# A change to a kernel

A Trainium2 kernel in raw Bass. Each change is traced through the code before it is run; then its result is given, and at the end why.

## The inputs

From the reference program:

~~~python
D_MODEL = 1024
BATCH = 1
SEQ = 256
DEPTH = 2
CTX_LEN = 256
GRID_W = 64
N_MIXERS = 2
N_HEADS = 16
N_KV_HEADS = 4
HEAD_DIM = D_MODEL // N_HEADS
KV_GROUP = N_HEADS // N_KV_HEADS
ROPE_PAIRS_PER_AXIS = HEAD_DIM // 4
ROPE_THETA = 10000.0
Q_BLOCK = 128
CONV_WIDTH = 31
CONV_PAD = CONV_WIDTH // 2
D_FF = (((8 * D_MODEL + 2) // 3 + 255) // 256) * 256
N_CONV_LAYERS = (DEPTH + N_MIXERS - 1) // N_MIXERS
N_ATTN_LAYERS = DEPTH // N_MIXERS
N_MOD = 6
EPS = 1e-6
HEAD_DIM_2 = 64
ROPE_DIMS = HEAD_DIM_2 // 4
ROPE_THETA_2 = 500000.0
CONV_W = 3
CONV_WIDTH_2 = 512
DIFF_HEADS = 4
DIFF_V_DIM = 2 * HEAD_DIM_2
NSA_HEADS = 8
NSA_GROUPS = 2
NSA_HPG = NSA_HEADS // NSA_GROUPS
CMP_BLOCK = 32
CMP_STRIDE = 16
SEL_BLOCK = 64
SEL_TOPK = 16
N_LOCAL_SEL = 2
WINDOW = 512
PHI_HIDDEN = 128
BRANCH_WIDTH = 512
N_BRANCHES = 3
D_FF_2 = 2816
ALPHA = (2 * DEPTH) ** 0.25
BETA = (8 * DEPTH) ** -0.25
LN_EPS = 1e-5
NEG = -1e30
BIG = 1e30
D_IN = sum(COL_SIZES)
def setup_inputs(seed=0):
    out = dict(first_inputs(seed))
    for name, value in second_inputs(seed + 1).items():
        if name != "x":
            out[name + "_2"] = value
    return out
def setup_inputs(seed=0):
    import zlib
    import numpy as np
    out = dict(_drawn_inputs(seed))
    spreads = {}
    factors = {'conv_b_pw1': 8.0,
     'conv_b_dw': 7.356,
     'conv_ln_b': 8.0,
     'conv_b_pw2': 6.771,
     'attn_q_g': 8.0,
     'attn_k_g': 8.0,
     'diff_subln_2': 8.0,
     'nsa_cmp_pos_2': 7.119,
     'ffn_conv_b_2': 6.073}
    for name, (base, spread) in spreads.items():
        noise = np.random.default_rng([zlib.crc32(name.encode()), seed]).standard_normal(out[name].shape)
        drawn = base * np.exp(spread * noise) if base else spread * noise
        out[name] = __import__('jax').numpy.asarray(drawn.astype(out[name].dtype))
    for name, factor in factors.items():
        out[name] = (out[name] * factor).astype(out[name].dtype)
    return out
~~~

## The kernel

This version passes the check below. Parts that the changes do not touch are left out, as marked.

~~~python
import numpy as np
from contextlib import ExitStack
import concourse.bass as bass
from concourse import mybir
F32 = mybir.dt.float32
F32R = mybir.dt.float32r
ACT = mybir.ActivationFunctionType
ALU = mybir.AluOpType
AX = mybir.AxisListType.X
D = 1024
T = 256
FT = 22
PIECE = 1024
NRAW = 7
# ... lines 15 to 21 left out
LAM_INIT = [0.8 - 0.6 * float(np.exp(-0.3 * l)) for l in range(2)]
CONVW = 31
PAD = 15
CONV_DVE = (0, 1, 2, 3)
CHUNK = 8
CHUNKS = [(i, min(CHUNK, CONVW - i)) for i in range(0, CONVW, CHUNK)]
# ... lines 28 to 38 stand in the diff
        for k in range(k0, k0 + kt):
            b.extend(("w", name, idx, k * 128, c0, 128, 128) for name, idx, c0 in tiles)
    def run(tiles, first, k0=0, kt=8, then=()):
        group(tiles[:first], k0, kt)
        mod(*then)
        for t in tiles[first:]:
            group([t], k0, kt)
    def cols(name, idx, c0, n, width):
# ... lines 47 to 53 stand in the diff
        for n in parts:
            run([(name, (l,), c0 + j * 128) for j in range(j0, j0 + n) for name, c0 in up], FIRST, then=() if j0 else then)
# ... lines 56 to 63 stand in the diff
    run([("attn_wk", (0,), m * 128) for m in range(2)], 2)
    cols("attn_wv", (0,), 0, 256, 256)
    mod("A")
    run([("attn_wq", (0,), m * 128) for m in range(8)], 1)
    mod("T0", "T1")
    run([("attn_wo", (0,), m * 128) for m in range(8)], FIRST)
    ffn(w13, "ffn_w2", 1, FFN1, ["G"])
    for l in range(2):
        def z(*tiles, first=1):
            run([("w_in_2", (l,), c0) for c0 in tiles], first)
        z(*[o + 128 * m for m in range(4) for o in (2048, 1536)], first=FIRST)
        cols("w_in_2", (l,), 2560, 512, 512)
        z(*[128 * m for m in (28, 29, 30, 32)])
        for kv in range(2):
            for k in range(16):
                b.append(("raw", "nsa_phi_w1_2", (l, kv), k * 128, 0, 128, 128))
# ... lines 80 to 84 left out
        for m in range(8):
            z(4376 + (16 + m) * 128)
            for br in range(3):
                group([("w_branch_2", (l, br), m * 128)], 0, 4)
        run([("w_o_2", (l,), m * 128) for m in range(8)], FIRST)
# ... lines 90 to 92 left out
    out, at = [], 0
# ... lines 94 to 100 left out
def vec_plan():
    off, at = {}, 0
    for name, n in (("c", 8), ("c_ctx", 8), ("b_mod", 96), ("norm_g", 64), ("conv_b_pw1", 16), ("conv_w_dw", 248),
# ... lines 104 to 115 left out
    off, at = {}, 0
# ... lines 117 to 126 left out
    def sig(self, name, *points):
        if name not in self.sems:
            self.sems[name] = self.make(name)
        self.value[name] = self.value.get(name, 0) + 1
        for p in points:
            assert not self.final or self.point[p] == (name, self.value[name]), p
            assert self.final or p not in self.point, p
            self.point[p] = (name, self.value[name])
        return self.sems[name]
    def on(self, *point):
        if not self.final:
            return None, 0
        name, v = self.point[point]
        return self.sems[name], v
# ... lines 141 to 145 left out
    def wait_ge(self, s, v):
        if s is not None and v > self.got.get(id(s), 0):
            self.e.wait_ge(s, v)
            self.got[id(s)] = v
# ... lines 150 to 157 left out
        self.ev, self.bufs, self.turn, self.held, self.until, self.before = ev, {}, {}, {}, {}, {}
# ... lines 159 to 180 left out
def build(nc, wstream, vecs_d, const_d, xin, out):
# ... lines 182 to 194 left out
    with ctx:
        def sb(name, shape, dt=F32):
            return ctx.enter_context(nc.sbuf_tensor(name, shape, dt))
        raw = sb("raw", [128, NRAW, PIECE])
# ... lines 199 to 206 left out
        MOD = sb("MOD", [128, 2, 48, 2])
        MA = sb("MA", [128, 2, 4, 2, 8])
# ... lines 209 to 227 left out
        sig, on, now = ev.sig, ev.on, ev.now
        s_raw = [ctx.enter_context(nc.semaphore(f"raw_landed{i}")) for i in range(NRAW)]
# ... lines 230 to 252 left out
        scratch(1, row=[0], sq=[1, 2, 3], acc=[4], t=[5, 6, 7], s=[8, 9, 10])
        scratch(2, hr=[1, 2, 3, 4, 7, 8], hq=[9, 10], wide=[5, 6])
        scratch(3, row=[0], p=[5, 6, 7, 8, 9, 10])
        scratch(4, row=[0], sq=[1, 2, 3], acc=[4], t=[5, 6, 7], s=[8, 9, 10])
# ... lines 257 to 268 left out
        def vec(name, i=0, n=1):
            return VEC[:, voff[name] + i:voff[name] + i + n]
        def mvec(l, which, s, k):
            return MOD[:, l, which * 8 + k, s:s + 1]
        def f32(ap):
            return ap.bitcast(F32)
        def H2(k):
# ... lines 276 to 297 left out
        cmp_v = MOD[0:15].rearrange("p a b c -> p (a b c)")[:, 0:128]
# ... lines 299 to 317 left out
        def sync(e):
            w = Seen(e)
            def load(dst, src, s):
                e.dma_start(dst, src).then_inc(s, 16)
            nv0, nc0 = voff["conv_b_pw1"], coff["ones"]
            load(VEC[:, 0:nv0], vecs_d[:, 0:nv0], s_vec)
            for p in range(npiece):
                if p >= NRAW:
                    if p - NRAW in israw:
# ... lines 327 to 337 stand in the diff
            for k in range(8):
                w.wait_ge(*on("x_out", k))
                load(out[k * 128:(k + 1) * 128, :], X[:, 0, k, :], s_out)
            e.wait_ge(s_out, 16 * 8)
        def tensor(e):
            w = Seen(e)
            queue = {raw_: [b for b in blocks if (b[4] == "raw") == raw_] for raw_ in (False, True)}
# ... lines 345 to 347 left out
            def block(kind):
                raw_ = kind == "raw"
                p, o, width, last, got = queue[raw_][at[raw_]]
                at[raw_] += 1
                assert got == kind, (got, kind, at)
                return p, o, last
            def bank(ring, key, *until):
# ... lines 355 to 361 stand in the diff
                        p, o, last = block("w")
                        hi, lo = (x[:, turn_of[p] % NPIECE, o:o + 128] for x in (whi, wlo))
                        turn_tag.setdefault(turn_of[p], key[0])
                        for key_ in keys:
                            tile_turn[key_] = turn_of[p]
                        xh, xl = src(k)
                        dst = got[ti][:, 0:n]
                        w.wait_ge(*on("lo", p))
                        for point in xon(k):
                            w.wait_ge(*on(*point))
                        e.matmul(dst, hi, xh, start=k == 0, stop=False)
                        e.matmul(dst, hi, xl, start=False, stop=False)
                        i = e.matmul(dst, lo, xh, start=False, stop=k == kt - 1)
# ... lines 375 to 382 stand in the diff
                got = [bank("pm", ("lin", key, s), *until(s)) for s in range(tiles)]
                for k in range(8):
                    p, o, last = block(kind)
                    hi, lo = (x[:, turn_of[p] % NPIECE, o:o + n] for x in (whi, wlo))
                    turn_tag.setdefault(turn_of[p], key)
# ... lines 388 to 390 left out
                    for point in xon(k):
                        w.wait_ge(*on(*point))
                    for s in range(tiles):
                        xa, xb = xh[:, s * 128:(s + 1) * 128], xl[:, s * 128:(s + 1) * 128]
                        e.matmul(got[s][:, 0:n], xa, hi, start=k == 0, stop=False)
                        e.matmul(got[s][:, 0:n], xb, hi, start=False, stop=False)
                        i = e.matmul(got[s][:, 0:n], xa, lo, start=False, stop=k == 7)
                        points = ([("wdone", p)] if last and s == tiles - 1 else []) + ([("lin", key, s)] if k == 7 else [])
# ... lines 399 to 408 stand in the diff
                    pieces.append(block("raw")[0])
                    block("raw")
                w.wait_ge(*landed(pieces[0]))
                w.wait_ge(*landed(pieces[1]))
                o = 2 * (MOST - 1 - m)
                last = m == n - 1 and half == 1
                for c in range(4):
                    p = pieces[c // 2]
                    i = e.matmul(dst[32 * c:32 * c + 32, :], csz[:, 4 * half + c, o:o + 32],
                                 raw[:, p % NRAW, (c % 2) * 512:(c % 2 + 1) * 512], start=m == half == 0, stop=last)
# ... lines 419 to 423 left out
            def feed(*names):
                pend.extend((name, m, half) for name in names for m in range(MODS[name][1]) for half in range(2))
            def bite(n):
                for name, m, half in pend[:n]:
                    mod_half(name, m, half)
                del pend[:n]
            def mod_tr(ring="pm"):
                for name in ends[:1]:
                    n = MODS[name][1]
                    t = slots.at(("row", name))
                    b = bank(ring, ("modtr", name), ("mods", name))
                    w.wait_ge(*con_in)
                    w.wait_ge(*on("row", name))
                    for j in range(4):
                        i = e.matmul(b[:, 2 * n * j:2 * n * (j + 1)], t[:, j * 128:(j + 1) * 128], con("blocks", 0, 2 * n),
                                     start=True, stop=True)
                    i.then_inc(sig("pe_mod", ("modtr", name)), 1)
                del ends[:1]
# ... lines 442 to 453 left out
            def acc_sums(S, n):
                bank("pst", ("stat", S), ("root", S))
# ... lines 456 to 460 left out
            def widen(S, n, *until, ring="pt", r=None):
                b = bank(ring, ("spread", S), *until)
                r = slots.at(("root", S))[:, 0:n // 4] if r is None else r
                w.wait_ge(*on("rec", S))
                for c in range(4):
                    i = e.matmul(b[:, c * n // 4:(c + 1) * n // 4], con("quad", c, c + 1).broadcast_to((128, 128)), r,
                                 start=True, stop=True)
                i.then_inc(sig("pe_stat", ("spread", S)), 1)
            def spread(S, n, until, root=None):
                b = bank("pt", ("spread", S), *until)
                col = slots.at(("root", S)) if root is None else root
                w.wait_ge(*on("rec", S))
                for c in range(n // 128):
                    i = e.matmul(b[:, c * 128:(c + 1) * 128], col[:, c:c + 1].broadcast_to((128, 128)), con("ident"),
                                 start=True, stop=True)
                i.then_inc(sig("pe_stat", ("spread", S)), 1)
            def residual(R, S, n):
                widen(S, n, ("rdone", R, 7))
            def x_sums(R, n):
                bank("pst", ("stat", R), ("root", R))
                for k in range(8):
                    w.wait_ge(*on("sq", R, k))
                    quarters(R, slots.at(("sq", R, k)), n, k == 0, k == 7, ("sums", R) if k == 7 else ("xsum", R, k))
                    bite(1)
# ... lines 485 to 498 stand in the diff
            def norm_sums(k, first, last):
                w.wait_ge(*on("fin", k))
                quarters("cz", Y[:, k * 512:(k + 1) * 512], 512, first, last, ("zsum", k))
                w.wait_ge(*on("sq", "cv", k))
                quarters("cv", slots.at(("sq", "cv", k)), 512, first, last, ("sums", "cv") if last else ("xsum", "cv", k))
# ... lines 504 to 506 left out
            for i_ in range(CONVW + 1):
                c, q = i_ // CHUNK, i_ % CHUNK
                w.wait_ge(*on("dg", c))
                if i_ == CONVW:
                    w.wait_ge(*on("shift"))
                dg = DG[:, c % 3, :, :, :]
                for ct in range(4):
                    for r in range(4):
                        rows = slice(32 * r, 32 * r + 32)
                        src = U[rows, 4 + ct, :, i_:i_ + T] if i_ < CONVW else two(slots.at("shift")[rows, :])
# ... lines 517 to 521 left out
                if i_ % 3 == 2 and i_ < 30:
                    bite(1)
                    if i_ == 29:
                        mod_tr("mods")
# ... lines 526 to 531 left out
                if i_ == 13:
                    w.wait_ge(*on("root", "cs"))
                    widen("cs", 512, ("shift",), ring="norm")
# ... lines 535 to 539 left out
            feed("N")
            norm_sums(2, False, False)
            norm_sums(3, False, False)
            bite(1)
            for k in range(4, 8):
                norm_sums(k, False, k == 7)
            bite(1)
# ... lines 547 to 550 left out
            bite(2)
            lin([("pw2", m) for m in range(FIRST)], 8, H2, 512, hx("cn"))
            mod_tr("pst")
            for m in range(FIRST, 8):
                lin([("pw2", m)], 8, H2, 512, hx("cn"))
            acc_sums("y0", 512)
            feed("F")
            bite(1)
# ... lines 559 to 561 left out
            def ffn(l, parts, n, S, Yk):
                src = H2 if n == 512 else H1
                j0 = 0
                for pi, cnt in enumerate(parts):
                    ups = [("up", l, j0 + j, s) for j in range(cnt) for s in range(2)]
                    lin(ups[:FIRST], 8, src, n, hx(S))
                    for u in ups[FIRST:]:
                        lin([u], 8, src, n, hx(S))
                    singles([("down", l, pi, m) for m in range(8)], FIRST, cnt, lambda k: hid(l, k, n), n,
# ... lines 571 to 574 left out
            feed("A")
            bite(1)
# ... lines 577 to 690 left out
            for l in range(2):
                DQ, DK, DV, NQ, KD, VD, YCh, YCl = MIX[l]
                xon = (lambda k: [("xp", k)]) if l == 0 else (lambda k: [("lnl", 0, 2, k)])
# ... lines 694 to 891 left out
                def centered(F, keys, kt, src, xo):
                    b = bank("pt", ("cq", l, F), ("cvar", l, F))
                    def squares(ms, first=False, last=False):
                        for m in ms:
                            t = slots.at(("csq", l, F, m))
                            w.wait_ge(*on("csq", l, F, m))
                            for c in range(2):
                                i_ = e.matmul(b[:, c:c + 1], t[:, c * 128:(c + 1) * 128], con("mean", 0, 1),
                                              start=first and m == 4 and c == 0, stop=last and m == 7 and c == 1)
                            i_.then_inc(sig("pe_stat", ("csum", l, F, m)), 1)
                    lin(keys[:4], kt, src, T, xo)
                    lin([keys[4]], kt, src, T, xo)
                    s = bank("pst", ("mean4", l, F), ("less4", l, F))
# ... lines 905 to 907 left out
                    lin([keys[5]], kt, src, T, xo)
                    lin([keys[6]], kt, src, T, xo)
                    squares((4, 0, 5, 1, 2), first=True)
                    lin([keys[7]], kt, src, T, xo)
# ... lines 912 to 922 left out
                for pi, cnt in enumerate(FFN1):
                    ups = [("up2", l, j0 + j, s) for j in range(cnt) for s in range(2)]
                    singles(ups, FIRST, 8, XS, T, lambda k: [("lnl", l, 1, k)])
# ... lines 926 to 928 left out
                    if pi == 0:
                        singles(keys, FIRST, cnt, src, T, xo)
# ... lines 931 to 934 left out
        def scalar(e):
# ... lines 936 to 938 left out
            def hi_to(key, ahead=None):
                for s in range(nxt[0], reach(key, ahead) + 1):
                    p = split_of[s]
                    w.wait_ge(*landed(p))
                    if s >= NPIECE:
                        w.wait_ge(*on("wdone", split_of[s - NPIECE]))
                    e.activation(whi[:, s % NPIECE, :], raw[:, p % NRAW, :], ACT.Copy).then_inc(sig("act_hi", ("hi", p)), 1)
                    nxt[0] = s + 1
            def buf(stage, ring, key, *until):
                for u in slots.take(stage, ring, key, *until):
# ... lines 949 to 953 left out
            def row(stage, name):
                t = buf(stage, "row", ("row", name), ("modtr", name))
                w.wait_ge(*on("modmm", name))
                e.activation(t, slots.at(("mod", name)), ACT.Copy).then_inc(sig("act_mod", ("row", name)), 1)
            def root(S, cols, until, eps="eps6"):
                t = buf(0, "root", ("root", S), until)
# ... lines 960 to 974 left out
                e.activation(shape(t), src, ACT.Square).then_inc(sig("act_sq", ("sq", S, k)), 1)
            def x_square(R, k, n):
                t = buf(1 if n == 512 else 4, "sq", ("sq", R, k), ("sums", R) if k == 7 else ("xsum", R, k))
                w.wait_ge(*on("x", R, k))
                src = X[:, 0:2, k, :] if n == 512 else X[:, 0, k, :]
# ... lines 980 to 987 stand in the diff
                                     bias=mvec(l, shift, s, k))
                i.then_inc(sig("act_x", ("xh", S, k)), 1)
            w.wait_ge(*vec_in)
            w.wait_ge(*on("zero"))
            e.activation(csz[:, :, 2 * MOST - 2:2 * MOST], vec("c", 0, 16).rearrange("p (s k) -> p k s", s=2), ACT.Silu).then_inc(
                sig("act_mod", ("sil",)), 1)
            preload(ACT.Sqrt)
            w.wait_ge(*x_in)
            for k in range(8):
# ... lines 997 to 1008 stand in the diff
                t = buf(1, "s", ("sg", j), ("ev", "pw1", 2 * j + 1))
                w.wait_ge(*on("lin", "pw1", 2 * j))
                e.activation(t, slots.at(("lin", "pw1", 2 * j)), ACT.Sigmoid, bias=vec("conv_b_pw1", 8 + j)).then_inc(
                    sig("act_ev", ("ev", "pw1", 2 * j)), 1)
                hi_to(("pw1", 2 * j + 1))
# ... lines 1014 to 1022 left out
            t = buf(1, "s", "shift", ("conv", 3), ("fin", 3))
            w.wait_ge(*on("spread", "cs"))
            e.activation(t, slots.at(("spread", "cs")), ACT.Copy).then_inc(sig("act_ev", ("shift",)), 1)
            conv_square(0)
            conv_square(1)
            hi_to(("pw1", 15), 1)
            row(1, "C")
            hi_to(("pw1", 15), 4)
# ... lines 1031 to 1038 left out
            for k in range(8):
                t = slots.at(("ct", k))
                w.wait_ge(*on("ct", k))
                e.activation(t, t, ACT.Silu, bias=vec("conv_ln_b", k), scale=vec("conv_ln_g", k)).then_inc(
                    sig("act_x", ("csl", k)), 1)
                w.wait_ge(*on("csl", k))
                e.activation(H2(k)[0], t, ACT.Copy).then_inc(sig("act_x", ("xh", "cn", k)), 1)
                if k == 1:
                    row(1, "N")
            for m in range(8):
# ... lines 1049 to 1053 left out
                e.activation(y, slots.at(("lin", "pw2", m)), ACT.Identity, bias=vec("conv_b_pw2", m)).then_inc(
# ... lines 1055 to 1057 left out
            def residual(R, S, n, name):
                root4(S, n)
                for k in range(8):
                    x_square(R, k, n)
                    if k == 5:
                        row(1 if n == 512 else 4, name)
                root4(R, n)
            residual("r0", "y0", 512, "F")
            preload(ACT.Silu)
            for k in range(8):
                modulated("n1", 0, 3, 2, k)
# ... lines 1069 to 1191 left out
            for l in range(2):
# ... lines 1193 to 1249 left out
                for n in range(11):
                    if n < 8:
                        nk = 128 * (n % 2 + 1)
                        p, sm = slots.at(("dp", l, n)), slots.at(("dsm", l, n))
                        for m in range(2):
                            w.wait_ge(*on("dneg", l, n, m))
                            pm = p[:, m * 256:m * 256 + nk]
# ... lines 1257 to 1278 left out
                    if 0 <= n - 2 < 8 and n % 2:
                        h = (n - 2) // 2
                        w.wait_ge(*on("dsum", l, h))
                        e.activation(dvar[:, 2 * h:2 * h + 2], slots.at(("dst", l, h))[:, 0:2], ACT.Copy).then_inc(
# ... lines 1283 to 1398 left out
                def centered(F, keys, then):
# ... lines 1400 to 1420 left out
                    for k in range(8):
                        t = slots.at(("lnt", l, F, k))
                        w.wait_ge(*on("lnt", l, F, k))
                        if l == 1 and F == 2:
                            e.activation(X[:, 0, k, :], t[:, 0:T], ACT.Identity, bias=vec(b, l * 8 + k)).then_inc(
                                sig("act_x", ("x_out", k), ("lnh", l, F, k)), 1)
                        else:
                            e.activation(XS(k)[0], t[:, 0:T], ACT.Identity, bias=vec(b, l * 8 + k)).then_inc(
# ... lines 1429 to 1431 left out
                for pi, cnt in enumerate(FFN1):
# ... lines 1433 to 1442 left out
                    for j in range(j0, j0 + cnt):
                        t = buf(st + 4, "cv", ("cv", l, j), ("fl", l, j))
                        for s in range(2):
# ... lines 1446 to 1449 left out
                            e.activation(t[:, s * T:(s + 1) * T], slots.at(("lin",) + key)[:, 0:T], ACT.Identity,
                                         scale=vec("ffn_conv_w_2", l * 132 + 88 + c), bias=vec("ffn_conv_b_2", l * 44 + c)).then_inc(
# ... lines 1452 to 1468 left out
        def vector(e):
            w = Seen(e)
            nxt = [0]
            def lo_to(key, ahead=None):
                for s in range(nxt[0], reach(key, ahead) + 1):
                    nxt[0] = s + 1
                    if on_pool(s):
                        continue
                    p = split_of[s]
                    i = s % NPIECE
                    w.wait_ge(*on("hi", p))
                    e.tensor_tensor(wlo[:, i, :], raw[:, p % NRAW, :], f32(whi[:, i, :]), ALU.subtract).then_inc(
                        sig("dve_lo", ("lo", p)), 1)
            def buf(stage, ring, key, *until):
                for u in slots.take(stage, ring, key, *until):
# ... lines 1484 to 1489 left out
            def acc_add(S, k, n):
# ... lines 1491 to 1495 left out
                e.tensor_tensor(acc, acc, slots.at(("sq", S, k))[:, 0:n], ALU.add).then_inc(sig("dve_acc", *points), 1)
            def rec(S, cols):
                t = slots.at(("root", S))[:, 0:cols]
                w.wait_ge(*on("root", S))
                e.reciprocal(t, t).then_inc(sig("dve_rec", ("rec", S)), 1)
            def rec4(S, n):
                t = slots.at(("root", S))[:, 0:n // 4]
# ... lines 1503 to 1527 stand in the diff
                    for s in range(segs):
                        c = slice(k * 512 + s * T, k * 512 + (s + 1) * T)
                        i = e.scalar_tensor_tensor(out=Hl[:, c], in0=t[:, s * T:(s + 1) * T], scalar=mvec(l, shift, s, k),
                                                   in1=f32(Hh[:, c]), op0=ALU.add, op1=ALU.subtract)
                    i.then_inc(sig("dve_x", ("xl", S, k)), 1)
                for k in range(8):
                    t = buf(stage, "t", ("mt", S, k), ("xl", S, k))
                    w.wait_ge(*on("spread", R))
                    if R != "x0":
                        w.wait_ge(*on("x", R, k))
                    for s in range(segs):
                        i = e.scalar_tensor_tensor(out=t[:, s * T:(s + 1) * T], in0=X[:, s, k, :], scalar=MA[:, l, slot, s, k:k + 1],
                                                   in1=r[:, s * T:(s + 1) * T], op0=ALU.mult, op1=ALU.mult)
# ... lines 1541 to 1548 stand in the diff
                n = segs * T
                stage = 1 if segs == 2 else 4
                r = slots.at(("spread", S))
                rec4(S, n)
                w.wait_ge(*on("ma", l, slot))
                def add(k):
                    t = slots.at(("rt", R, k))
                    xs = X[:, 0:2, k, :] if segs == 2 else X[:, 0, k, :]
                    w.wait_ge(*on("rt", R, k))
                    e.tensor_tensor(xs, xs, two(t) if segs == 2 else t[:, 0:T], ALU.add).then_inc(sig("dve_x", ("x", R, k)), 1)
                def low(k):
                    w.wait_ge(*on("xph", k))
                    e.tensor_tensor(XS(k)[1], X[:, 0, k, :], f32(XS(k)[0]), ALU.subtract).then_inc(sig("dve_x", ("xp", k)), 1)
                for k in range(8):
                    t = buf(stage, "t", ("rt", R, k), ("x", R, k))
                    w.wait_ge(*on("spread", S))
                    for s in range(segs):
                        i = e.scalar_tensor_tensor(out=t[:, s * T:(s + 1) * T], in0=Y[:, k * 512 + s * T:k * 512 + (s + 1) * T],
                                                   scalar=MA[:, l, slot, s, k:k + 1], in1=r[:, s * T:(s + 1) * T],
                                                   op0=ALU.mult, op1=ALU.mult)
                    i.then_inc(sig("dve_x", ("rt", R, k), *([("rdone", R, 7)] if k == 7 else [])), 1)
                    if pool:
                        if k % 2:
                            add(k - 1)
                    else:
                        if k:
                            add(k - 1)
                        if k > 1:
                            low(k - 2)
                if pool:
                    rec4(R, n)
                else:
                    add(7)
                    low(6)
                    low(7)
# ... lines 1584 to 1594 stand in the diff
            def tap(n=1):
                for k, i in taps[:n]:
                    y = two(Y[:, k * 512:(k + 1) * 512])
                    u = U[:, k, :, i:i + T]
                    wt = vec("conv_w_dw", i * 8 + k)
                    points = [("tap", k, i)] + ([("cv", k)] if i == CONVW - 1 else [])
                    if i == 0:
                        w.wait_ge(*on("u", k))
                        c = e.tensor_scalar(y, u, wt, vec("conv_b_dw", k), ALU.mult, ALU.add)
                    else:
                        w.wait_ge(*on("tap", k, i - 1))
                        c = e.scalar_tensor_tensor(out=y, in0=u, scalar=wt, in1=y, op0=ALU.mult, op1=ALU.add)
                    c.then_inc(sig("dve_conv", *points), 1)
                del taps[:n]
            for j in range(8):
                lo_to(("pw1", 2 * j))
# ... lines 1611 to 1613 left out
                w.wait_ge(*on("ev", "pw1", 2 * j))
                w.wait_ge(*on("lin", "pw1", 2 * j + 1))
                e.scalar_tensor_tensor(out=U[:, j, :, PAD:PAD + T], in0=two(slots.at(("lin", "pw1", 2 * j + 1))),
                                       scalar=vec("conv_b_pw1", j), in1=two(t), op0=ALU.add, op1=ALU.mult).then_inc(
                    sig("dve_u", ("u", j), ("ev", "pw1", 2 * j + 1)), 1)
                lo_to(("pw1", 2 * j + 1))
                if j >= 2:
                    tap(5)
            def shift(k):
                y = Y[:, k * 512:(k + 1) * 512]
                w.wait_ge(*on("shift"))
                w.wait_ge(*on("cv", k))
                e.tensor_tensor(y, y, slots.at("shift"), ALU.subtract).then_inc(sig("dve_y", ("fin", k)), 1)
            tap(32)
            shift(0)
            shift(1)
            tap(len(taps))
            shift(2)
            shift(3)
            lo_to(("pw1", 15), 2)
            mod_add("C")
            for r in range(4):
                w.wait_ge(*on("conv", r))
                e.tensor_scalar(Y[:, (4 + r) * 512:(5 + r) * 512], slots.at(("conv", r)), vec("conv_b_dw", 4 + r), None,
                                ALU.add).then_inc(sig("dve_y", ("fin", 4 + r)), 1)
            mod_scale(0, 1, 2, 1, 0.0)
            lo_to(("pw1", 15), 4)
# ... lines 1641 to 1649 left out
            def conv_lo(k):
                w.wait_ge(*on("xh", "cn", k))
                e.tensor_tensor(H2(k)[1], slots.at(("ct", k)), f32(H2(k)[0]), ALU.subtract).then_inc(sig("dve_x", ("xl", "cn", k)), 1)
# ... lines 1653 to 1665 left out
            for m in range(8):
# ... lines 1667 to 1669 left out
                if m == 5:
                    mod_add("N")
                    mod_scale(0, 2, 4, 2, 1.0)
            residual("r0", "y0", 0, 1, 2)
            mod_add("F")
            modulated("n1", "r0", 0, 2, 3, 2)
            def ffn(l, parts, n, Yk):
                j0 = 0
                for pi, cnt in enumerate(parts):
                    def low(j):
                        hi, lo = hid(l, j - j0, n)
                        w.wait_ge(*on("hidh", l, j))
                        e.tensor_tensor(lo, slots.at(("fs", l, j))[:, 0:n], f32(hi), ALU.subtract).then_inc(
                            sig("dve_hid", ("hidl", l, j)), 1)
# ... lines 1684 to 1689 left out
                        e.tensor_tensor(t, slots.at(("lin", "up", l, j, 1))[:, 0:n], t, ALU.mult).then_inc(
                            sig("dve_hid", ("fm", l, j), ("ev", "up", l, j, 1)), 1)
# ... lines 1692 to 1695 left out
                    for m in range(8):
                        lo_to(("down", l, pi, m))
                        if pi:
# ... lines 1699 to 1701 left out
                            e.tensor_tensor(y, slots.at(("lin", "down", l, pi, m))[:, 0:n], y, ALU.add).then_inc(
# ... lines 1703 to 1728 left out
            def rope(key, dst, src, cs, sn, done):
# ... lines 1730 to 1732 left out
                e.tensor_tensor(dst, src, con(cs), ALU.mult).then_inc(sig("dve_rope", ("rcos", key)), 1)
                w.wait_ge(*on("rcos", key))
                e.tensor_tensor(dst, dst, t, ALU.add).then_inc(sig("dve_rope", done), 1)
# ... lines 1736 to 1776 left out
            def lam_end(l):
# ... lines 1778 to 1783 left out
                e.tensor_scalar(SM[:, o + 7:o + 8], SM[:, o + 6:o + 7], LAM_INIT[l], None, ALU.add).then_inc(
# ... lines 1785 to 1827 left out
            for l in range(2):
# ... lines 1829 to 1845 left out
                def compress(kv, src):
# ... lines 1847 to 1857 left out
                    e.tensor_tensor(kb3, kb3, pos, ALU.add).then_inc(sig("dve_cmp", ("kbp", l, kv)), 1)
# ... lines 1859 to 1868 left out
                def early(i):
                    what = EARLY[i]
                    if what[0] == "values":
                        key = f"val{l}"
                        lo_to((key,))
                        for s in range(2):
                            w.wait_ge(*on("vda", l, s))
                            e.tensor_scalar(gate3[:, s, :], gate3[:, s, :], 0.5, 0.5, ALU.mult, ALU.add).then_inc(
# ... lines 1877 to 1884 left out
                def masked(b, n, qt, p, mx, mask_point, neg_point):
                    mask = con("causal", 128, 256) if qt == 0 else con("causal")
                    e.tensor_tensor_reduce(p, b, mask, 1.0, 0.0, ALU.add, ALU.max, mx[:, 0:1]).then_inc(
# ... lines 1888 to 1914 left out
                def ya(j):
# ... lines 1916 to 1922 left out
                    e.tensor_tensor(a, slots.at(("lin", "ya", l, j, 1))[:, 0:T], a, ALU.mult).then_inc(
                        sig("dve_ya", ("ev", "ya", l, j, 1)), 1)
# ... lines 1925 to 1927 left out
                    e.scalar_tensor_tensor(out=c[:, 1:T], in0=a[:, 0:T - 1], scalar=wt[1], in1=c[:, 1:T], op0=ALU.mult,
                                           op1=ALU.add).then_inc(sig("dve_ya"), 1)
                    w.wait_ge(*now("dve_ya"))
                    e.scalar_tensor_tensor(out=c[:, 2:T], in0=a[:, 0:T - 2], scalar=wt[0], in1=c[:, 2:T], op0=ALU.mult,
                                           op1=ALU.add).then_inc(sig("dve_ya"), 1)
# ... lines 1933 to 1935 left out
                    e.tensor_tensor(a, slots.at(("lin", "ya", l, j, 2))[:, 0:T], c, ALU.mult).then_inc(
                        sig("dve_ya", ("ev", "ya", l, j, 2)), 1)
# ... lines 1938 to 1946 left out
                def c_first(qt):
# ... lines 1948 to 1951 left out
                    for par in range(2):
                        e.tensor_tensor(s3[:, par:8:2, :], slots.at(("cs", l, qt, par))[:, 0:60].rearrange("p (h n) -> p h n", h=4),
                                        con("cmpadd", qt * 15, qt * 15 + 15).rearrange("p (o n) -> p o n", o=1).broadcast_to((128, 4, 15)),
                                        ALU.add).then_inc(sig("dve_cmp", ("cadd", l, qt, par)), 1)
# ... lines 1956 to 1960 left out
                def c_second(qt):
# ... lines 1962 to 1965 left out
                    e.tensor_reduce(rr[:, 8:16], s3, AX, ALU.add).then_inc(sig("dve_cmp"), 1)
# ... lines 1967 to 2042 left out
                for m in range(8):
# ... lines 2044 to 2046 left out
                    for br in range(3):
# ... lines 2048 to 2059 left out
                        e.scalar_tensor_tensor(out=t2 if br else mg, in0=gt, scalar=1.0, in1=slots.at(("lin",) + key)[:, 0:T],
                                               op0=ALU.add, op1=ALU.mult).then_inc(sig("dve_y", ("ev",) + key), 1)
                        if br:
                            w.wait_ge(*on("ev", *key))
                            e.tensor_tensor(mg, mg, t2, ALU.add).then_inc(sig("dve_y", ("mgadd" if br == 1 else "mg", l, m)), 1)
# ... lines 2065 to 2068 left out
                def centered(F, keys, then):
# ... lines 2070 to 2075 left out
                    def tile(m):
                        w.wait_ge(*on("lin", *keys[m]))
                        w.wait_ge(*on("pre", l, F, m))
                        e.tensor_tensor(ysl(m), slots.at(("lin",) + keys[m])[:, 0:T], ysl(m), ALU.add).then_inc(
# ... lines 2080 to 2120 left out
                    e.tensor_tensor(ds, ds, ysl(7), ALU.add).then_inc(sig("dve_y", ("ldsum", l, F)), 1)
# ... lines 2122 to 2138 left out
                    def low(k):
                        w.wait_ge(*on("lnh", l, F, k))
                        e.scalar_tensor_tensor(out=XS(k)[1], in0=slots.at(("lnt", l, F, k))[:, 0:T], scalar=vec(bn, l * 8 + k),
                                               in1=f32(XS(k)[0]), op0=ALU.add, op1=ALU.subtract).then_inc(
                            sig("dve_x", ("lnl", l, F, k)), 1)
# ... lines 2144 to 2160 left out
                for pi, cnt in enumerate(FFN1):
# ... lines 2162 to 2166 left out
                    def low(j):
                        w.wait_ge(*on("fh", l, j))
                        e.tensor_tensor(FH[l][1][:, j - j0, :], slots.at(("cv", l, j))[:, T:2 * T], f32(FH[l][0][:, j - j0, :]),
                                        ALU.subtract).then_inc(sig("dve_hid", ("fl", l, j)), 1)
                    for j in range(j0, j0 + cnt):
                        t = slots.at(("cv", l, j))
                        for s in range(2):
# ... lines 2174 to 2179 left out
                            e.scalar_tensor_tensor(out=cv[:, 1:T], in0=bk[:, 0:T - 1], scalar=vec("ffn_conv_w_2", c + 44),
                                                   in1=cv[:, 1:T], op0=ALU.mult, op1=ALU.add).then_inc(sig("dve_hid", ("cv1", l, j, s)), 1)
                            w.wait_ge(*on("cv1", l, j, s))
                            e.scalar_tensor_tensor(out=cv[:, 2:T], in0=bk[:, 0:T - 2], scalar=vec("ffn_conv_w_2", c),
                                                   in1=cv[:, 2:T], op0=ALU.mult, op1=ALU.add).then_inc(
# ... lines 2185 to 2194 left out
                    if pi == 0:
                        for m in range(8):
                            lo_to(keys[m])
                            w.wait_ge(*on("lin", *keys[m]))
                            e.scalar_tensor_tensor(out=Y[:, m * T:(m + 1) * T], in0=X[:, 0, m, :], scalar=ALPHA,
                                                   in1=slots.at(("lin",) + keys[m])[:, 0:T], op0=ALU.mult, op1=ALU.add).then_inc(
# ... lines 2201 to 2205 left out
        def gpsimd(e):
            w = Seen(e)
            nxt = [0]
            def lo_to(key, ahead=None):
                for s in range(nxt[0], reach(key, ahead) + 1):
                    nxt[0] = s + 1
                    if not on_pool(s):
                        continue
                    p = split_of[s]
                    i = s % NPIECE
                    w.wait_ge(*on("hi", p))
                    e.tensor_tensor(wlo[:, i, :], raw[:, p % NRAW, :], f32(whi[:, i, :]), ALU.subtract).then_inc(
                        sig("pool_lo", ("lo", p)), 1)
            def residual(R, segs):
                for k in (1, 3, 5, 7):
                    t = slots.at(("rt", R, k))
                    xs = X[:, 0:2, k, :] if segs == 2 else X[:, 0, k, :]
                    w.wait_ge(*on("rt", R, k))
                    e.tensor_tensor(xs, xs, two(t) if segs == 2 else t[:, 0:T], ALU.add).then_inc(sig("pool_x", ("x", R, k)), 1)
# ... lines 2225 to 2255 left out
            for l in range(2):
                st = 10 + 10 * l
                lo_to(("mb", l, 7, 2), 0)
                def centered(F, keys):
# ... lines 2260 to 2268 left out
                    e.tensor_tensor(ds, ysl(4), ysl(5), ALU.add).then_inc(sig("pool_ds", ("ds5", l, F)), 1)
                    w.wait_ge(*on("ds5", l, F))
                    w.wait_ge(*on("cent", l, F, 6))
                    e.tensor_tensor(ds, ds, ysl(6), ALU.add).then_inc(sig("pool_ds", ("ds6", l, F)), 1)
# ... lines 2273 to 2276 left out
                    for k in range(8):
                        w.wait_ge(*on("lnt", l, F, k))
                        e.tensor_tensor(X[:, 0, k, :], slots.at(("lnt", l, F, k))[:, 0:T],
                                        vec(b, l * 8 + k).broadcast_to((128, T)), ALU.add).then_inc(
# ... lines 2281 to 2376 left out
def stream_array(a):
    plan, total = stream_plan()
    w = np.zeros((total // PIECE, 128, PIECE), np.float32)
    for at, (kind, name, idx, r0, c0, n, width) in plan:
        dst = w[at // PIECE, :, at % PIECE:at % PIECE + n]
        src = np.asarray(a[name])[idx]
# ... lines 2383 to 2411 left out
~~~

## The check

Each version is built for the chip and then run in the instruction-level simulator with its race detector on. The run must end, and the outputs must be finite and agree with the reference within bounds. A version can fail by a data race, a semaphore race, a deadlock, NaN or inf, wrong values, a read of memory that it has not written, or a refusal by the build. The simulator fills memory that was never written with NaN and refuses most reads of bytes that still belong to an earlier tile.

## Change 1, to the kernel above

~~~diff
--- before.py
+++ after.py
@@ -28,11 +28,14 @@
 FFN0 = [8, 7, 7]
 FFN1 = [11, 11]
 FIRST = 4
-MODS = {"S": (0, 4), "C": (4, 4), "N": (8, 2), "F": (10, 3), "A": (13, 3), "T0": (16, 4), "T1": (20, 2),
-        "G": (22, 2)}
+MODS = {"S0": (0, 2, 2), "S1": (1, 2, 2), "C": (4, 4, 1), "N": (8, 2, 1), "F": (10, 3, 1), "A": (13, 3, 1),
+        "T0": (16, 4, 1), "T1": (20, 2, 1), "G": (22, 2, 1)}
 MOST = 4
 EARLY = [("kc",), ("vc",), ("kdup", 0), ("kdup", 1), ("hidden",), ("values",), ("nq", 0), ("nq", 1), ("nq", 2), ("nq", 3)]
 LATE = [("ya", j) for j in range(4)] + [("gate", m) for m in range(16)]
+def mod_groups(name):
+    g0, n, by = MODS[name]
+    return range(g0, g0 + n * by, by)
 def stream_blocks():
     b = []
     def group(tiles, k0=0, kt=8):
@@ -47,7 +50,7 @@
         b.extend(("w", name, idx, k * 128, c0, n, width) for k in range(8))
     def mod(*names):
         for name in names:
-            for g in range(MODS[name][0], sum(MODS[name])):
+            for g in mod_groups(name):
                 b.extend(("raw", "w_mod", (g // 12,), k * 128, g % 12 * 512, 512, 512) for k in range(8))
     def ffn(up, down, l, parts, then=()):
         j0 = 0
@@ -56,8 +59,13 @@
             run([(down, (l,), m * 128) for m in range(8)], FIRST, j0, n)
             j0 += n
     w13 = (("ffn_w1", 0), ("ffn_w3", 0))
-    mod("S")
-    run([("conv_w_pw1", (0,), (o + j) * 128) for j in range(8) for o in (8, 0)], FIRST)
+    pw1 = [("conv_w_pw1", (0,), (o + j) * 128) for j in range(8) for o in (8, 0)]
+    mod("S0")
+    group(pw1[:FIRST], 0, 4)
+    mod("S1")
+    group(pw1[:FIRST], 4, 4)
+    for t in pw1[FIRST:]:
+        group([t])
     mod("C")
     run([("conv_w_pw2", (0,), m * 128) for m in range(8)], FIRST, then=["N"])
     ffn(w13, "ffn_w2", 0, FFN0, ["F"])
@@ -327,11 +335,11 @@
                         w.wait_ge(*on("wdone", p - NRAW))
                     else:
                         w.wait_ge(*on("lo", p - NRAW))
-                load(raw[:, p % NRAW, :], wstream[p], s_raw[p % NRAW])
-                if p == 2:
+                if p == 1:
                     load(CON[:, 0:nc0], const_d[:, 0:nc0], s_con)
                     for seg in range(2):
                         load(X[:, seg, :, :], xin[seg], s_x)
+                load(raw[:, p % NRAW, :], wstream[p], s_raw[p % NRAW])
                 if p == 20:
                     load(CON[:, nc0:], const_d[:, nc0:], s_rest)
                     load(VEC[:, nv0:], vecs_d[:, nv0:], s_rest)
@@ -355,7 +363,7 @@
                 for u in slots.take(part[0], ring, key, *until):
                     w.wait_ge(*u)
                 return slots.at(key)
-            def lin(keys, kt, src, n, xon, until=None):
+            def lin(keys, kt, src, n, xon, until=None, between=lambda k: None):
                 got = [bank("pm", ("lin",) + key, *(until(key) if until else [("ev",) + key])) for key in keys]
                 for k in range(kt):
                     for ti, key in enumerate(keys):
@@ -375,8 +383,9 @@
                         points = ([("wdone", p)] if last else []) + ([("lin",) + key] if k == kt - 1 else [])
                         if points:
                             i.then_inc(sig("pe_lin", *points), 1)
-            def singles(keys, first, *a, **k):
-                lin(keys[:first], *a, **k)
+                    between(k)
+            def singles(keys, first, *a, between=lambda k: None, **k):
+                lin(keys[:first], *a, between=between, **k)
                 for key in keys[first:]:
                     lin([key], *a, **k)
             def lin_tok(key, kind, n, tiles, src, xon, until):
@@ -399,10 +408,10 @@
                         if points:
                             i.then_inc(sig("pe_lin", *points), 1)
             def mod_half(name, m, half):
-                first, n = MODS[name]
+                n = MODS[name][1]
                 if m == half == 0:
                     w.wait_ge(*on("sil"))
-                    bank("pst" if name[0] == "T" else "pm", ("mod", name), ("row", name))
+                    bank("pst" if name[0] == "T" or name == "S1" else "pm", ("mod", name), ("row", name))
                 dst = slots.at(("mod", name))
                 pieces = []
                 for q in range(2):
@@ -485,14 +494,18 @@
                 mod_tr()
             def hx(S):
                 return lambda k: [("xh", S, k), ("xl", S, k)]
-            feed("S")
-            bite(4)
+            feed("S0", "S1")
+            bite(3)
             acc_sums("x0", 512)
-            bite(2)
+            bite(1)
+            mod_tr()
             widen("x0", 512, ("mt", "n0", 7))
-            bite(2)
-            mod_tr()
-            singles([("pw1", 2 * j + s) for j in range(8) for s in range(2)], FIRST, 8, H2, 512, hx("n0"))
+            def second(k):
+                if k < 4:
+                    bite(1)
+                if k == 3:
+                    mod_tr()
+            singles([("pw1", 2 * j + s) for j in range(8) for s in range(2)], FIRST, 8, H2, 512, hx("n0"), between=second)
             feed("C")
             part[0] = -1
             got = [bank("conv", ("conv", r), ("fin", 4 + r)) for r in range(4)]
@@ -980,8 +993,7 @@
                 e.activation(two(t) if n == 512 else t[:, 0:T], src, ACT.Square).then_inc(sig("act_sq", ("sq", R, k)), 1)
             def modulated(S, l, shift, segs, k):
                 t = slots.at(("mt", S, k))
-                w.wait_ge(*on("mod", l, 2 * shift))
-                w.wait_ge(*on("mod", l, 2 * shift + 1))
+                w.wait_ge(*on("mod", l, 2 * shift + k // 4))
                 w.wait_ge(*on("mt", S, k))
                 for s in range(segs):
                     i = e.activation(Hh[:, k * 512 + s * T:k * 512 + (s + 1) * T], t[:, s * T:(s + 1) * T], ACT.Identity,
@@ -997,12 +1009,17 @@
                 acc_square(1, "x0", k, X[:, 0:2, k, :], two)
             root4("x0", 512)
             preload(ACT.Sigmoid)
-            row(1, "S")
+            row(1, "S0")
             hi_to(("pw1", 0), -3)
             for k in range(8):
                 modulated("n0", 0, 0, 2, k)
-                if k < 4:
-                    hi_to(("pw1", 0), k - 2)
+                if k == 0:
+                    hi_to(("pw1", 0), -2)
+                if k == 3:
+                    row(1, "S1")
+                    hi_to(("pw1", 0), -1)
+                if k == 4:
+                    hi_to(("pw1", 0), 0)
             w.wait_ge(*rest_in)
             for j in range(8):
                 hi_to(("pw1", 2 * j))
@@ -1503,25 +1520,27 @@
                 w.wait_ge(*on("root", S))
                 e.reciprocal(t, t).then_inc(sig("dve_rec", ("rec", S)), 1)
             def mod_add(name):
-                g0, n = MODS[name]
+                g0, n, by = MODS[name]
                 new = slots.at(("modtr", name))[:, 0:8 * n].rearrange("p (j g s) -> p j g s", j=4, g=n)
-                bm = vec("b_mod", 4 * g0, 4 * n).rearrange("p (g j o) -> p j g o", g=n, o=1).broadcast_to((128, 4, n, 2))
-                dst = MOD[:, :, :, :].rearrange("p l a s -> p (l a) s")[:, 4 * g0:4 * (g0 + n), :]
+                at = slice(g0, g0 + (n - 1) * by + 1, by)
+                bm = vec("b_mod", 0, 96).rearrange("p (g j o) -> p j g o", j=4, o=1)[:, :, at, :].broadcast_to((128, 4, n, 2))
+                dst = MOD[:, :, :, :].rearrange("p l a s -> p (l a) s").rearrange("p (g j) s -> p j g s", j=4)[:, :, at, :]
                 w.wait_ge(*vec_in)
                 w.wait_ge(*on("modtr", name))
-                e.tensor_tensor(dst.rearrange("p (g j) s -> p j g s", g=n), new, bm, ALU.add).then_inc(
-                    sig("dve_mod", ("mods", name), *[("mod", g // 12, g % 12) for g in range(g0, g0 + n)]), 1)
-            def mod_scale(l, slot, which, gi, plus):
-                w.wait_ge(*on("mod", l, 2 * which))
-                w.wait_ge(*on("mod", l, 2 * which + 1))
+                e.tensor_tensor(dst, new, bm, ALU.add).then_inc(
+                    sig("dve_mod", ("mods", name), *[("mod", g // 12, g % 12) for g in mod_groups(name)]), 1)
+            def mod_scale(l, slot, which, gi, plus, k0=0, k1=8):
+                for g in range(k0 // 4, k1 // 4):
+                    w.wait_ge(*on("mod", l, 2 * which + g))
                 for s in range(2):
-                    i = e.scalar_tensor_tensor(out=MA[:, l, slot, s, :], in0=MOD[:, l, which * 8:which * 8 + 8, s], scalar=plus,
-                                               in1=vec("norm_g", (l * 4 + gi) * 8, 8), op0=ALU.add, op1=ALU.mult)
-                i.then_inc(sig("dve_mod", ("ma", l, slot)), 1)
+                    i = e.scalar_tensor_tensor(out=MA[:, l, slot, s, k0:k1], in0=MOD[:, l, which * 8 + k0:which * 8 + k1, s],
+                                               scalar=plus, in1=vec("norm_g", (l * 4 + gi) * 8 + k0, k1 - k0), op0=ALU.add,
+                                               op1=ALU.mult)
+                i.then_inc(sig("dve_mod", ("ma", l, slot, k0), *([("ma", l, slot)] if k1 == 8 else [])), 1)
             def modulated(S, R, l, slot, shift, segs, meanwhile=lambda k: None):
                 stage = 1 if segs == 2 else 4
                 r = slots.at(("spread", R))
-                w.wait_ge(*on("ma", l, slot))
+                w.wait_ge(*on("ma", l, slot, 0))
                 def low(k):
                     t = slots.at(("mt", S, k))
                     w.wait_ge(*on("xh", S, k))
@@ -1541,8 +1560,10 @@
                     i.then_inc(sig("dve_x", ("mt", S, k)), 1)
                     if k == 0:
                         low(0)
-                    if k > 1:
+                    if k > 1 and (k != 4 or R != "x0"):
                         low(k - 1)
+                    if k == 3 and R == "x0":
+                        low(3)
                     meanwhile(k)
                 low(7)
             def residual(R, S, l, slot, segs, pool=True):
@@ -1584,11 +1605,18 @@
             for k in range(1, 7):
                 acc_add("x0", k, 512)
             rec4("x0", 512)
-            mod_add("S")
-            mod_scale(0, 0, 1, 0, 1.0)
+            mod_add("S0")
+            mod_scale(0, 0, 1, 0, 1.0, 0, 4)
             w.wait_ge(*x_in)
-            lo_to(("pw1", 0), -3)
-            modulated("n0", "x0", 0, 0, 0, 2, lambda k: lo_to(("pw1", 0), k - 2) if k < 4 else None)
+            def first_norm(k):
+                if k in (0, 2):
+                    lo_to(("pw1", 0), k // 2 - 3)
+                if k == 3:
+                    mod_add("S1")
+                    mod_scale(0, 0, 1, 0, 1.0, 4, 8)
+                if k in (4, 6):
+                    lo_to(("pw1", 0), k // 2 - 3)
+            modulated("n0", "x0", 0, 0, 0, 2, first_norm)
             w.wait_ge(*rest_in)
             w.wait_ge(*on("pad"))
             taps = [(k, i) for pair in (CONV_DVE[c:c + 2] for c in range(0, len(CONV_DVE), 2)) for i in range(CONVW) for k in pair]
~~~

### Trace

**Step 1. The hunks in order.**
- `MODS` gains a stride. "S" (groups 0–3) becomes S0 (groups 0, 2) and S1 (groups 1, 3); `mod_groups` is added.
- Stream order becomes S0, k 0–3 of four pw1 tiles, S1, k 4–7, then the rest.
- The CON and X loads move from after raw piece 2 to before piece 1.
- `lin` and `singles` gain `between`. `mod_half` puts S1 in a `pst` bank.
- Tensor start: S0 is transposed before `widen`; S1 runs in four bites inside the first `lin`.
- Scalar `modulated` waits on one group, `k // 4`; `row(1, "S1")` follows k = 3.
- `mod_add` uses strided slices of MOD and b_mod. `mod_scale` takes `k0, k1`. Vector `modulated` waits on `("ma", l, slot, 0)`.
- Vector: `low(3)` moves to k = 3; `first_norm` runs S1's add and scale there.

**Step 2. Groups and operands of `mod_add`.** S0 gives range(0, 4, 2) = 0, 2 and S1 gives range(1, 5, 2) = 1, 3. The slices are 0:3:2 and 1:4:2, two groups each. MOD's 96 columns split into 24 groups of 4, so `dst` is (128, 4, 2, 2), the shape of `new` from 16 columns and of `bm`. Shift is which = 0 (groups 0, 1) and scale is which = 1 (groups 2, 3). S0 therefore carries both halves for k 0–3 and S1 for k 4–7. The shapes and contents agree.

**Step 3. Stream against consumption.** S0 has 2 groups × 8 blocks of 512, which is pieces 0–7. Four tiles by four k-blocks of 128 fill pieces 8 and 9. S1 takes pieces 10–17, and k 4–7 take 18 and 19. The tensor queue keeps raw and weight blocks apart: four halves of S0, then `lin` k = 0..3 with one bite each, draining S1's four halves. Pieces and reads match.

Could the seven raw slots stall? Piece 15 (slot 1) needs piece 8's lo, which Vector issues or Pool makes around k = 0. Piece 16 needs piece 9's lo, at k = 2. Piece 18 needs piece 11, used by S1 itself. No cycle appears in these.

**Step 4. The S1 loop across engines.** Could Vector block in `mod_add("S1")` while Tensor still needs something from it? Tensor reaches `mod_tr` for S1 after `lin` at k = 3, which needs `("xl", "n0", 3)`. Vector's trip k = 3 runs stt 3, `low(2)`, then `if k == 3 and R == "x0": low(3)`, and only then `meanwhile(3)`. Scalar runs `modulated` k = 3 before `row(1, "S1")`. The early `low(3)` is what breaks the cycle, and k = 4 skips it so it is not signalled twice.

**Step 5. hi and lo turns.** With pw1,0 ending at turn 3, ahead −3, −2, −1, 0 name turns 0–3. Scalar makes turn 0 before the loop, 1 after k = 0, 2 after k = 3 and 3 after k = 4. Vector asks at k = 0, 2, 4, 6. `lin` k = 2 needs turn 1, requested before S1's add. The order holds.

**Step 6. PSUM slots.** S1's accumulator takes `pst`, whose earlier holder ("stat", "x0") is released by the root. `mod_tr` for S1 takes a `pm` bank while four are held by `lin`. A ring of six would wrap to S0's bank, released by `("row", "S0")`; a ring of four would stall. The ring sizes are in left-out lines, so this stays open.

**Step 7. The DMA move.** s_con and s_x receive the same loads, only earlier. Waits on them count the same totals. Nothing changes there except time.

**Step 8. Who orders MA columns 4–7?** In the old code `mod_scale` wrote all eight and `modulated` waited on `("ma", l, slot)`. Now the first call, `mod_scale(0, 0, 1, 0, 1.0, 0, 4)`, signals `("ma", 0, 0, 0)`. On dve_mod the values are: S0 add 1, this scale 2, S1 add 3, second scale 4, the last carrying `("ma", 0, 0, 4)` and `("ma", 0, 0)`.

`modulated` waits once, before the loop: `w.wait_ge(*on("ma", l, slot, 0))`, which is dve_mod ≥ 2.

**Step 9. The trip k = 4 by hand.** At the end of trip 3 `mod_scale(..., 4, 8)` waits for the S1 add (value 3) and issues two instructions writing `MA[:, 0, 0, 0, 4:8]` and `MA[:, 0, 0, 1, 4:8]`. Trip 4 then does:
- `buf(stage, "t", ("mt", S, 4), ("xl", S, 4))`. The ring is slots 5, 6, 7, so k = 4 reuses k = 1's and waits on `("xl", "n0", 1)`, a dve_x value from trip 2.
- `w.wait_ge(*on("spread", R))`, already satisfied, so `Seen` emits nothing.
- the `R != "x0"` wait, skipped.
- the stt with `scalar=MA[:, l, slot, s, k:k + 1]`, reading column 4.

None of these is dve_mod ≥ 4. Does program order on Vector close it? The Trainium skill's Vector page says the flush between operations does not make a same-engine read-after-write safe; a [P,1] operand read without a semaphore came back stale. The kernel agrees in its habits: `mod_scale` itself waits on `("mod", ...)` from the same engine, and `tap` waits on its own earlier tap. The page also says one intervening operation removed the stale value on silicon, and here the s = 1 scale lies between write and read for s = 0. That is an observation about timing; no wait orders the pair, so a race detector still has an unordered write and read.

**Step 10. Could another wait cover it transitively?** Scalar waits on `("mod", 0, 1)`, and k = 4 there needs mt 4, which comes after the read. `low(4)` comes at k = 5, also after. The printed `("ma", 0, 0, 4)` point has no waiter in the loop. Nothing closes the suspicion.

**Step 11. Other users of the changed points.** Other `mod_scale` calls use 0..8 and signal both `("ma", l, slot, 0)` and `("ma", l, slot)`. Later `modulated` and `residual` calls stay ordered.

**Step 12. Weighing.** The unordered MA write and read on Vector occurs on every schedule, early in the run. A stall from the unseen `pm` ring size is only possible. The forecast is a data race on MA columns 4–7 at trip k = 4.

Verdict before the run: it fails with a data race (chance of passing: 10 in 100).

### Result

The version failed with a data race.

~~~text
RaceCondition: Single-core race (core 0)
READ(MA) without proper synchronization with prior op WRITE(MA) which is DVE instruction #30, but this READ is only synchronized with DVE instructions through #29.
Prior Instruction I-4668 : DVE TensorScalarPtr wait:S[dve_mod]>=3 out=[dt.float32@MA_set+4:[[128, 128], [1, 4]]] in=[dt.float32@MOD_set+24:[[192, 128], [2, 4]], 1, dt.float32@VEC_set+116:[[1500, 128], [1, 4]]] op0=AluOpType.add reverse0=False op1=AluOpType.mult reverse1=False apply_transpose=False is_tensor_scalar_addr=False is_scalar_tensor_tensor=True is_tensor_tensor_scan=False negate_second_output=False 
Current Instruction I-4671 : DVE TensorScalarPtr wait:S[dve_x]>=5 out=[dt.float32@tmpb_set+3072:[[5632, 128], [1, 256]]] in=[dt.float32@X_set+1024:[[4096, 128], [1, 256]], dt.float32@MA_set+4:[[128, 128], [1, 1]], dt.float32@pb5_set:[[512, 128], [1, 256]]] op0=AluOpType.mult reverse0=False op1=AluOpType.mult reverse1=False apply_transpose=False is_tensor_scalar_addr=False is_scalar_tensor_tensor=True is_tensor_tensor_scan=False negate_second_output=False 
~~~

## Trying a fix

Step 9 found it: I-4668, DVE instruction #30, writes MA columns 4–7 for s = 0; trip 4's I-4671 reads column 4, waiting only for dve_x >= 5, synchronized through #29. The missing wait is `("ma", l, slot)` at k = 4; waiting before the loop would deadlock.

~~~diff
--- before.py
+++ after.py
@@ -1552,4 +1552,6 @@
                 for k in range(8):
                     t = buf(stage, "t", ("mt", S, k), ("xl", S, k))
+                    if k == 4:
+                        w.wait_ge(*on("ma", l, slot))
                     w.wait_ge(*on("spread", R))
                     if R != "x0":
~~~

The point rides on the s = 1 scale, dve_mod value 4, and that instruction follows the s = 0 write, so both are counted before column 4 is read. Vector issues it in trip 3, so the wait cannot block itself. Other calls signal both points with one increment, and `Seen` drops their second wait. No new increment is added. What remains is a fault hidden later in the run, such as the unseen `pm` ring; that risk is modest. Chance of passing: 85 in 100.

The patched version passed the check.

The run confirms that the added wait removes the reported race and that the build and simulator accept the version; the patched version was not run on a chip. The patch cures the fault: trip 4 now waits for the increment on the second `mod_scale` call's last instruction. It gives up no part of the change, and where one call signals both points `Seen` emits no second wait. The try named the `pm` ring as a fault that could be hidden later in the run, but the stall that step 6 feared would have come earlier: I-4668 waits for S1's add, which waits for S1's `mod_tr`, so the failing run had already got that bank.

## Why change 1 failed

The rule, from the Vector page of the Trainium skill and enforced here by the race detector, is that queue order and the flush do not make a same-engine read-after-write safe. In the kernel before the change `w.wait_ge(*on("ma", l, slot))` stood behind a single `mod_scale` call that wrote all eight columns. Chip harm is unclear: one intervening operation removed the stale scalar on silicon, and here the s = 1 scale intervenes.

The trace in hindsight. The forecast was right, and by the true cause: steps 8 to 10 decided it. Step 6 rested on left-out ring sizes; the failing run, which reached I-4668, had already settled the feared `pm` stall for the simulator. The patched version keeps those lines, and its pass settles there the raw slots, the loop across engines and the turn order of steps 3 to 5.

To carry over. When one write guarded by one wait is split into parts written at different times, check that a wait, the reader's own or one that it reaches through another wait, or an explicit drain orders each reader after the part it reads, also on the same Vector queue.
